# A change to a kernel

A Trainium2 kernel in Tile for eight cores. Each change is traced through the code before it is run; then its result is given, and at the end why.

## The inputs

From the reference program:

~~~python
D_MODEL = 2048
BATCH = 1
SEQ = 256
DEPTH = 1
HEAD_DIM = 128
ATTN_Q_HEADS = 16
ATTN_KV_HEADS = 4
ATTN_GROUP = ATTN_Q_HEADS // ATTN_KV_HEADS
IDX_HEADS = 16
IDX_DIM = 64
TOPK_MAX = 256
Q_BLOCK = 128
RET_HEADS = 8
RET_QK_DIM = 128
RET_V_DIM = 256
RET_CHUNK = 128
ROPE_BASE = 10000.0
D_FF = 4 * D_MODEL
EPS = 1e-6
ATTN_W = ATTN_Q_HEADS * HEAD_DIM
KV_W = ATTN_KV_HEADS * HEAD_DIM
IDX_Q_W = IDX_HEADS * IDX_DIM
RET_QK_W = RET_HEADS * RET_QK_DIM
RET_V_W = RET_HEADS * RET_V_DIM
IN_SPLITS = (ATTN_W, KV_W, KV_W, IDX_Q_W, IDX_DIM, IDX_HEADS,
             RET_QK_W, RET_QK_W, RET_V_W, RET_V_W, D_MODEL, D_MODEL)
D_IN = ATTN_W + 2 * KV_W + IDX_Q_W + IDX_DIM + IDX_HEADS + 2 * RET_QK_W + 2 * RET_V_W + 2 * D_MODEL
kernel_name = "hybrid_dsa_retention_gated_block"
_drawn_inputs = setup_float32
def setup_float32(seed: int = 0) -> dict:
    key = jax.random.key(0)
    ks = jax.random.split(key, 14)
    def w(k, shape, fan_in):
        return jax.random.normal(k, shape, jnp.float32) * fan_in ** -0.5
    def gain(k, shape):
        return 1.0 + 0.02 * jax.random.normal(k, shape, jnp.float32)
    return {
        "x": jax.random.normal(ks[0], (BATCH, SEQ, D_MODEL), jnp.float32),
        "ln1_g": gain(ks[1], (DEPTH, D_MODEL)),
        "w_in": w(ks[2], (DEPTH, D_MODEL, D_IN), D_MODEL),
        "q_norm_g": gain(ks[3], (DEPTH, HEAD_DIM)),
        "k_norm_g": gain(ks[4], (DEPTH, HEAD_DIM)),
        "ret_gn_g": gain(ks[5], (DEPTH, RET_V_W)),
        "ret_gn_b": 0.02 * jax.random.normal(ks[6], (DEPTH, RET_V_W), jnp.float32),
        "w_up_attn": w(ks[7], (DEPTH, ATTN_W, D_MODEL), ATTN_W),
        "w_up_ret": w(ks[8], (DEPTH, RET_V_W, D_MODEL), RET_V_W),
        "w_out": w(ks[9], (DEPTH, D_MODEL, D_MODEL), D_MODEL),
        "ln2_g": gain(ks[10], (DEPTH, D_MODEL)),
        "w_ff1": w(ks[11], (DEPTH, D_MODEL, D_FF), D_MODEL),
        "w_ff2": w(ks[12], (DEPTH, D_FF, D_MODEL), D_FF),
    }
def setup_float32(seed=0):
    import zlib
    import numpy as np
    out = dict(_drawn_inputs(seed))
    spreads = {}
    factors = {'ln1_g': 2.672,
     'q_norm_g': 8.0,
     'k_norm_g': 8.0,
     'ret_gn_g': 8.0,
     'ret_gn_b': 8.0,
     'ln2_g': 9.87}
    for name, (base, spread) in spreads.items():
        noise = np.random.default_rng([zlib.crc32(name.encode()), seed]).standard_normal(out[name].shape)
        drawn = base * np.exp(spread * noise) if base else spread * noise
        out[name] = __import__('jax').numpy.asarray(drawn.astype(out[name].dtype))
    for name, factor in factors.items():
        out[name] = (out[name] * factor).astype(out[name].dtype)
    return out
def setup_inputs():
    return {k: jnp.asarray(v).astype(jnp.bfloat16) for k, v in setup_float32(0).items()}
~~~

## The kernel

This version passes the check below. Lines that stand in the diff are not repeated here, as marked.

~~~python
import numpy as np
from concourse import bass, mybir
BF = mybir.dt.bfloat16
F32 = mybir.dt.float32
ACTF = mybir.ActivationFunctionType
ALU = mybir.AluOpType
AX = mybir.AxisListType
G8 = [list(range(8))]
D = 2048
EPS = 1e-6
NEG = -1e30
O_AQ, O_AK, O_AV, O_IQ, O_IK, O_IW = 0, 2048, 2560, 3072, 4096, 4160
O_RQ, O_RK, O_RV, O_RG, O_GA, O_GB = 4176, 5200, 6224, 8272, 10320, 12368
SCALE = 128 ** -0.5
def input_shard_spec():
    return {}
def _tables():
    pos = np.arange(256, dtype=np.float64)
    inv = 10000.0 ** (-np.arange(0, 128, 2, dtype=np.float64) / 128)
    ang = pos[:, None] * inv[None]
    cs = np.stack([np.cos(ang), np.sin(ang)], 1)
    rot = np.zeros((8, 256, 2, 2, 64), np.float32)
    for h in range(8):
        lg = np.log(1.0 - 2.0 ** (-5.0 - h))
        gq = np.exp(lg * pos)
        gk = np.exp(-lg * pos) * SCALE
        rot[h, :, :, 0] = cs * gq[:, None, None]
        rot[h, :, :, 1] = cs * gk[:, None, None]
# ... lines 29 to 34 stand in the diff
            for i in range(16):
                ca[c, t * 16 + i] = np.where(np.arange(256) <= t * 128 + 16 * c + i, 0.0, NEG)
    return rot, con, ca
def kernel(tc, ins, outs):
    nc = tc.nc
    V, S, P, T, Y = nc.vector, nc.scalar, nc.gpsimd, nc.tensor, nc.sync
    rot_np, con_np, ca_np = _tables()
    rot_d = nc.inline_tensor(rot_np, name="rot_tab")
    con_d = nc.inline_tensor(con_np, name="con_tab")
    ca_d = nc.inline_tensor(ca_np, name="ca_tab")
    pid = nc.partition_id()
    c256 = pid * 256
    c128 = pid * 128
    kvo = (pid // 2) * 128
    x_d = ins["x"][0]
    xv = x_d.rearrange("(t p) d -> p t d", p=128)
    w_in = ins["w_in"][0].rearrange("(k p) n -> p k n", p=128)
    w_ua = ins["w_up_attn"][0].rearrange("(k p) n -> p k n", p=128)
    w_ur = ins["w_up_ret"][0].rearrange("(k p) n -> p k n", p=128)
    w_o = ins["w_out"][0].rearrange("(k p) n -> p k n", p=128)
    w_1 = ins["w_ff1"][0].rearrange("(k p) n -> p k n", p=128)
    w_2 = ins["w_ff2"][0].rearrange("(k p) n -> p k n", p=128)
    out_d = outs[0][0]
    ds = bass.ds
    SYNC = mybir.DependencyInfo(mybir.DependencyClass.Sync, mybir.DependencyReason.DATA)
    hist = []
    def load(out, in_, lag=3, slow=False):
        i = Y.dma_start(out, in_, allow_slow_non_contiguous=slow)
        if len(hist) >= lag:
            tc.add_manual_dep(i.ins, hist[-lag].ins.name, SYNC, reason="bounded loads in flight")
        hist.append(i)
    def ts(out, in0, s1, s2, op0, op1):
        return V.tensor_scalar(out, in0, s1, s2, op0, op1)
    def mul(out, in0, s1):
        return V.tensor_scalar(out, in0, s1, 0.0, ALU.mult, ALU.add)
    with (
        tc.sbuf_pool(name="cst", bufs=1) as cp,
        tc.sbuf_pool(name="agb", bufs=1) as ap,
        tc.sbuf_pool(name="wk", bufs=2) as wk,
        tc.sbuf_pool(name="wgt", bufs=1) as wp,
# ... lines 75 to 81 stand in the diff
        e_a = ap.tile([128, 8, 2, 256], BF, name="e_a")
# ... lines 83 to 90 stand in the diff
        ones = cp.tile([128, 128], F32, name="ones")
        V.memset(ones[:], 1.0)
        onesb = cp.tile([128, 1], BF, name="onesb")
# ... lines 94 to 99 stand in the diff
        wg = wp.tile([128, 16, 256], BF, name="wg", tag="sD")
        for j in range(4):
            load(xt[:, :, j * 512:(j + 1) * 512], xv[:, :, j * 512:(j + 1) * 512], lag=6)
            load(wg[:, j * 4:(j + 1) * 4], w_in[:, j * 4:(j + 1) * 4, ds(O_RG + c256, 256)], lag=6)
        wi = wp.tile([128, 16, 194], BF, name="wi")
        load(wi[:, :, 192:194], w_in[:, :, ds(O_IW + pid * 2, 2)], slow=True, lag=5)
        for j in range(2):
# ... lines 107 to 124 stand in the diff
        for j in range(2):
            ks = slice(j * 8, j * 8 + 8)
            load(wa[:, ks, 0:256], w_in[:, ks, ds(O_AQ + c256, 256)])
            load(wa[:, ks, 256:384], w_in[:, ks, ds(O_AK + kvo, 128)])
# ... lines 129 to 134 stand in the diff
                ks = slice(j * 8, j * 8 + 8)
                load(wab[:, ks, g], w_in[:, ks, ds(o + c256, 256)])
        xo = cp.tile([128, 2, 256], BF, name="xo", tag="c1a")
        load(xo[:], x_d[:, ds(c256, 256)].rearrange("(t p) d -> p t d", p=128))
        g2t = cp.tile([128, 2], BF, name="g2t")
        load(g2t[:], ins["ln2_g"][0][ds(c256, 256)].rearrange("(k p) -> p k", p=128), slow=True)
        wur = wp.tile([128, 16, 256], BF, name="wur", tag="sU")
        wua = wp.tile([128, 16, 256], BF, name="wua", tag="sV")
        wo = wp.tile([128, 16, 256], BF, name="wo")
        for w, d in ((wur, w_ur), (wua, w_ua), (wo, w_o)):
            for j in range(2):
# ... lines 146 to 160 stand in the diff
                    T.transpose(ptx[:, k4, t * 128:(t + 1) * 128], xt[:, t, k * 128:(k + 1) * 128], idb[:])
# ... lines 162 to 167 stand in the diff
                self.ps = [pm.tile([128, 512], F32, name="ps", tag="pm") for _ in range(2)]
                self.w, self.n = w, n
                self.todo = []
                if lo:
                    for j in range(2):
                        self.todo += [(hh, k) for k in range(j * 8, j * 8 + 8)] + [(hl, k) for k in range(j * 8, j * 8 + 8)]
                else:
                    self.todo = [(hh, k) for k in range(16)]
                self.i = 0
            def run(self, cnt):
                for _ in range(cnt):
                    src, k = self.todo[self.i]
                    for t in range(2):
                        T.matmul(self.ps[t][:, 0:self.n], src[:, k, t * 128:(t + 1) * 128], self.w[:, k, 0:self.n],
# ... lines 182 to 194 stand in the diff
            S.activation(junk[:], xt[:, t], ACTF.Square, scale=float(D) ** -0.5, accum_out=ms[:, t:t + 1])
        r = cp.tile([128, 2], F32, name="r")
        ts(ms[:], ms[:], EPS, 0.0, ALU.add, ALU.add)
        P.tensor_tensor(r[:], ms[:], mh[:, 0:2], ALU.pow)
        rh = cp.tile([128, 2], F32, name="rh")
        mul(rh[:], r[:], 0.5)
        rr = cp.tile([128, 2], F32, name="rr")
# ... lines 202 to 207 stand in the diff
        iqk = cp.tile([128, 2, 256], F32, name="iqk", tag="c2a")
# ... lines 209 to 236 stand in the diff
                pl = pa.tile([128, 512], F32, name="pl", tag="pa")
                T.matmul(pl[:, 0:n], iqT[h * 64:(h + 1) * 64, t * 128:(t + 1) * 128], ikT[h * 64:(h + 1) * 64, 0:n], start=True, stop=True)
                if h == 0:
                    ts(sc[:, t, 0:n], pl[:, 0:n], 0.0, iwt[:, t, 0:1], ALU.max, ALU.mult)
                else:
# ... lines 242 to 261 stand in the diff
        for t in range(2):
            xin = psr[t][:, 0:256].rearrange("p (q h d) -> p q h d", q=2, h=2)
            t1 = wk.tile([128, 2, 2, 64], F32, name="rt1", tag="f256", bufs=6)
            t2 = wk.tile([128, 2, 2, 64], F32, name="rt2", tag="f256", bufs=6)
            for h in range(2):
                V.scalar_tensor_tensor(t1[:, :, h], xin[:, :, h], r[:, t:t + 1], rot[:, t, 0], ALU.mult, ALU.mult)
                V.scalar_tensor_tensor(t2[:, :, h], xin[:, :, h], r[:, t:t + 1], rot[:, t, 1], ALU.mult, ALU.mult)
# ... lines 269 to 341 stand in the diff
                T.matmul(pg[:, ct], wab[:, k, g, ct * 128:(ct + 1) * 128], hh[:, k], start=(k == 0), stop=(k == 15))
            tg = wk.tile([128, 256], F32, name="tg", tag="f256", bufs=6)
# ... lines 344 to 350 stand in the diff
                T.transpose(pto[:, f, t * 128:(t + 1) * 128], orb[:, t, f * 128:(f + 1) * 128], idb[:])
# ... lines 352 to 407 stand in the diff
        V.tensor_copy(g2f[:], g2t[:])
        g2h = cp.tile([128, 2], F32, name="g2h")
        mul(g2h[:], g2f[:], 0.5)
# ... lines 411 to 417 stand in the diff
                load(w1[j][:, ks], w_1[:, ks, ds(pid * 1024 + j * 512, 512)])
        mT = [cp.tile([128, 2, 128], BF, name=f"mT{h}") for h in range(2)]
        hs = [slice(0, 128), slice(128, 256)]
        pus = [pm.tile([128, 2, 2, 128], F32, name="pu", tag="pm") for _ in range(2)]
        m1s = [wk.tile([128, 2, 128], F32, name="m1", tag="m1") for _ in range(2)]
        def up(s, h):
            w, e = ((wur, e_r), (wua, e_a))[s]
            for ct in range(2):
# ... lines 426 to 437 stand in the diff
        x2g = [cp.tile([128, 2, 128], BF, name=f"x2g{h}") for h in range(2)]
        for h in range(2):
            px = pm.tile([128, 2, 128], F32, name="px", tag="pm")
            for ct in range(2):
                for k in range(16):
                    T.matmul(px[:, ct], wo[:, k, ct * 128:(ct + 1) * 128], e_m[h][:, k // 2, k % 2], start=(k == 0), stop=(k == 15))
                V.scalar_tensor_tensor(x2g[h][:, ct], px[:, ct], g2h[:, ct:ct + 1], xgT[:, ct, hs[h]], ALU.mult, ALU.add)
            send(e_x[h][:], x2g[h][:], repeat="R p f t -> S p R f t")
            V.scalar_tensor_tensor(x2T[:, :, hs[h]], px[:], 0.5, xoT[:, :, hs[h]], ALU.mult, ALU.add)
        w2 = []
        for j in range(4):
            w2.append(wp.tile([128, 16, 256], BF, name=f"w2_{j}", tag="s" + "DEUV"[j]))
            for q in range(2):
                ks = slice(q * 8, q * 8 + 8)
                load(w2[j][:, ks], w_2[:, j * 16 + q * 8:j * 16 + q * 8 + 8, ds(c256, 256)])
        x2q = cp.tile([128, 2, 256], BF, name="x2q", tag="c1a")
        S.activation(x2q[:], x2T[:], ACTF.Square, scale=float(D) ** -0.5)
        e_h = [wp.tile([128, 8, 8, 128], BF, name=f"e_h{h}", tag="s" + "HC"[h]) for h in range(2)]
        e_oo = ap.tile([128, 2, 8, 256], BF, name="e_oo", tag="e_ro")
        e_o = [e_oo[:, 0], e_oo[:, 1]]
        hT = [cp.tile([128, 8, 128], BF, name=f"hT{h}", tag="c2" + "ed"[h]) for h in range(2)]
        def ff1(h, j):
            pf = pm.tile([128, 4, 128], F32, name="pf", tag="pm")
            for ct in range(4):
                for k in range(16):
                    T.matmul(pf[:, ct], w1[j][:, k, ct * 128:(ct + 1) * 128], e_x[h][:, k // 2, k % 2], start=(k == 0), stop=(k == 15))
            rl_ = wk.tile([128, 4, 128], F32, name="rl_", tag="rl_")
            S.activation(rl_[:], pf[:], ACTF.Relu)
            V.tensor_tensor(hT[h][:, j * 4:(j + 1) * 4], rl_[:], rl_[:], ALU.mult)
        ff1(0, 0)
        pss2 = pa.tile([128, 512], F32, name="pss2", tag="pa")
        for t in range(2):
            for ct in range(2):
                T.matmul(pss2[:, t:t + 1], x2q[:, ct, hs[t]], onesb[:], start=(ct == 0), stop=(ct == 1))
        ssb = cp.tile([128, 2], F32, name="ssb")
        V.tensor_copy(ssb[:], pss2[:, 0:2])
        send(e_s[:], ssb[:], repeat="R p t -> S p R t")
        cc_cm.__exit__(None, None, None)
        cc2_cm = tc.collective(replica_groups=G8, shared_outs=[e_h[0][:], e_h[1][:], e_oo[:]], sems=4)
        cc = cc2_cm.__enter__()
        sem_i[0] = 0
        x2k = cp.tile([128, 2, 256], F32, name="x2k", tag="c2b")
        pxk = pt.tile([128, 2, 256], F32, name="pxk", tag="pt")
        for t in range(2):
            for ct in range(2):
                T.transpose(pxk[:, t, ct * 128:(ct + 1) * 128], x2T[:, ct, hs[t]], idf)
        V.tensor_copy(x2k[:], pxk[:])
        ff1(0, 1)
        send(e_h[0][:], hT[0][:], repeat="R p f t -> S p R f t")
        s2 = cp.tile([128, 2], F32, name="s2")
        V.reduce_sum(s2[:], e_s[:].rearrange("p r t -> p t r"), axis=AX.X)
        r2 = cp.tile([128, 2], F32, name="r2")
        ts(s2[:], s2[:], EPS, 0.0, ALU.add, ALU.add)
        V.reciprocal(r2[:], s2[:])
        ff1(1, 0)
        ff1(1, 1)
        send(e_h[1][:], hT[1][:], repeat="R p f t -> S p R f t")
        for t in range(2):
            pz = pm.tile([128, 256], F32, name="pz", tag="pm")
            for k in range(64):
                T.matmul(pz[:], e_h[t][:, k // 8, k % 8], w2[k // 16][:, k % 16], start=(k == 0), stop=(k == 63))
            ob = cp.tile([128, 256], BF, name=f"ob{t}")
            V.scalar_tensor_tensor(ob[:], pz[:], r2[:, t:t + 1], x2k[:, t], ALU.mult, ALU.add)
            send(e_o[t], ob[:], repeat="R p f -> S p R f")
            Y.dma_start(out_d[t * 128:(t + 1) * 128, :], e_o[t].rearrange("p r f -> p (r f)"))
        cc2_cm.__exit__(None, None, None)
~~~

## The check

Each version is built for the chip and then run in the instruction-level simulator with its race detector on. The run must end, and the outputs must be finite and agree with the reference within bounds. A version can fail by a data race, a semaphore race, a deadlock, NaN or inf, wrong values, a read of memory that it has not written, or a refusal by the build. The simulator fills memory that was never written with NaN and refuses most reads of bytes that still belong to an earlier tile. Tile gives a tile its slot at its first write; tiles of one tag take their slots in the order in which the code first writes them, while other ready work may be reordered; a deadlock over slots is found when the kernel is built.

## Change 1, to the kernel above

~~~diff
--- before.py
+++ after.py
@@ -29,6 +29,11 @@
     s = np.arange(128)
     tri = (s[None, :] >= s[:, None]).astype(np.float32)
     con = np.concatenate([np.eye(128, dtype=np.float32), tri, np.ones((128, 128), np.float32), tri], 1)
+    sel = np.zeros((128, 2, 32), np.float32)
+    for p in range(128):
+        for t in range(2):
+            sel[p, t, t * 16 + p % 16] = 1.0
+    con = np.concatenate([con, sel.reshape(128, 64)], 1)
     ca = np.zeros((8, 32, 256), np.float32)
     for c in range(8):
         for t in range(2):
@@ -75,7 +80,7 @@
         tc.psum_pool(name="pm", bufs=4) as pm,
         tc.psum_pool(name="pt", bufs=2) as pt,
         tc.psum_pool(name="pa", bufs=2) as pa,
-        tc.manual_schedule(engines={mybir.EngineType.PE, mybir.EngineType.SP}),
+        tc.manual_schedule(engines={mybir.EngineType.PE, mybir.EngineType.SP, mybir.EngineType.Activation, mybir.EngineType.DVE, mybir.EngineType.Pool}),
     ):
         e_b = ap.tile([128, 2, 256], BF, name="e_b")
         e_r = ap.tile([128, 8, 2, 256], BF, name="e_r", tag="e_ro")
@@ -83,8 +88,19 @@
         e_m = [ap.tile([128, 8, 2, 128], BF, name=f"e_m{h}") for h in range(2)]
         e_x = [ap.tile([128, 8, 2, 128], BF, name=f"e_x{h}") for h in range(2)]
         e_s = ap.tile([128, 8, 2], F32, name="e_s")
-        rs_o = ap.tile([32, 256], F32, name="rs_o")
+        e_sc = ap.tile([128, 512], F32, name="e_sc")
         sc = ap.tile([128, 2, 256], F32, name="sc")
+        cc_cm = tc.collective(
+            replica_groups=G8,
+            shared_outs=[e_sc[:], e_b[:], e_r[:], e_a[:], e_m[0][:], e_m[1][:], e_x[0][:], e_x[1][:], e_s[:]],
+            sems=12)
+        cc = cc_cm.__enter__()
+        sem_i = [0]
+        def send(dst, src, **kw):
+            sm_ = cc.sems[sem_i[0]]
+            sem_i[0] += 1
+            n = cc.remote_dma_broadcast_einops(dst, src, remote_sem=sm_, **kw)
+            cc.wait_inc(sm_, n, acquire=[dst])
         idb = cp.tile([128, 128], BF, name="idb")
         P.memset(idb[:], 0.0)
         P.affine_select(out=idb[:], in_=idb[:], compare_op=ALU.not_equal, fill=1.0, base=0, pattern=[[-1, 128]], channel_multiplier=1)
@@ -94,6 +110,9 @@
         V.memset(onesb[:], 1.0)
         mh = cp.tile([128, 3], F32, name="mh")
         V.memset(mh[:], -0.5)
+        V.memset(sc[:, 0, 128:256], 0.0)
+        warm = cp.tile([128, 1], F32, name="warm")
+        S.activation(warm[:], mh[:, 0:1], ACTF.Tanh)
         g1r = cp.tile([16, 128], BF, name="g1r")
         S.dma_start(g1r[:], ins["ln1_g"][0].rearrange("(k p) -> k p", p=128))
         xt = wp.tile([128, 2, D], BF, name="xt", tag="sE")
@@ -107,18 +126,8 @@
             ks = slice(j * 8, j * 8 + 8)
             load(wi[:, ks, 0:128], w_in[:, ks, ds(O_IQ + c128, 128)], lag=4)
             load(wi[:, ks, 128:192], w_in[:, ks, O_IK:O_IK + 64], lag=4)
-        con = cp.tile([128, 512], F32, name="con")
+        con = cp.tile([128, 576], F32, name="con")
         load(con[:], con_d[:])
-        wr = wp.tile([128, 16, 512], BF, name="wr", tag="sA")
-        rot = cp.tile([128, 2, 2, 2, 64], F32, name="rot", tag="c4")
-        for j in range(2):
-            ks = slice(j * 8, j * 8 + 8)
-            load(wr[:, ks, 0:128], w_in[:, ks, ds(O_RQ + c128, 128)])
-            load(wr[:, ks, 128:256], w_in[:, ks, ds(O_RK + c128, 128)])
-            load(wr[:, ks, 256:512], w_in[:, ks, ds(O_RV + c256, 256)])
-            load(rot[:, j], rot_d[ds(pid, 1), j * 128:(j + 1) * 128].rearrange("o p a b d -> p (o a) b d"))
-        ca = cp.tile([32, 256], F32, name="ca")
-        load(ca[:], ca_d[ds(pid, 1)].rearrange("o p s -> (o p) s"))
         wa = wp.tile([128, 16, 512], BF, name="wa", tag="sB")
         qkg = cp.tile([128, 2, 128], BF, name="qkg")
         gn = cp.tile([128, 2, 256], BF, name="gn")
@@ -129,6 +138,16 @@
             load(wa[:, ks, 384:512], w_in[:, ks, ds(O_AV + kvo, 128)])
             load(qkg[:, j], ins["q_norm_g" if j == 0 else "k_norm_g"][0].partition_broadcast(128))
             load(gn[:, j], ins["ret_gn_g" if j == 0 else "ret_gn_b"][0][ds(c256, 256)].partition_broadcast(128))
+        ca = cp.tile([32, 256], F32, name="ca")
+        load(ca[:], ca_d[ds(pid, 1)].rearrange("o p s -> (o p) s"))
+        wr = wp.tile([128, 16, 512], BF, name="wr", tag="sA")
+        rot = cp.tile([128, 2, 2, 2, 64], F32, name="rot", tag="c4")
+        for j in range(2):
+            ks = slice(j * 8, j * 8 + 8)
+            load(wr[:, ks, 0:128], w_in[:, ks, ds(O_RQ + c128, 128)])
+            load(wr[:, ks, 128:256], w_in[:, ks, ds(O_RK + c128, 128)])
+            load(wr[:, ks, 256:512], w_in[:, ks, ds(O_RV + c256, 256)])
+            load(rot[:, j], rot_d[ds(pid, 1), j * 128:(j + 1) * 128].rearrange("o p a b d -> p (o a) b d"))
         wab = wp.tile([128, 16, 2, 256], BF, name="wab", tag="sC")
         for g, o in enumerate((O_GA, O_GB)):
             for j in range(2):
@@ -146,15 +165,13 @@
                 ks = slice(j * 8, j * 8 + 8)
                 load(w[:, ks], d[:, ks, ds(c256, 256)])
         g1f = cp.tile([128, 16], F32, name="g1f")
-        V.memset(sc[:], 0.0)
-        V.memset(rs_o[:], 0.0)
         hhl = wp.tile([128, 2, 16, 256], BF, name="hhl", tag="sH")
         hh, hl = hhl[:, 0], hhl[:, 1]
         ptg = pa.tile([128, 16], BF, name="ptg", tag="pa")
         T.transpose(ptg[:], g1r[:], idb[0:16, 0:16])
         V.tensor_copy(g1f[:], ptg[:])
-        def trans_x(kq):
-            ptx = pt.tile([128, 4, 256], BF, name="ptx", tag="pt")
+        ptxs = [pt.tile([128, 4, 256], BF, name="ptx", tag="pt") for _ in range(2)] + [pa.tile([128, 4, 256], BF, name="ptx", tag="pa") for _ in range(2)]
+        for kq, ptx in enumerate(ptxs):
             for k4 in range(4):
                 k = kq * 4 + k4
                 for t in range(2):
@@ -162,6 +179,8 @@
             for k4 in range(4):
                 k = kq * 4 + k4
                 S.activation(hh[:, k], ptx[:, k4], ACTF.Copy, scale=g1f[:, k:k + 1])
+            for k4 in range(4):
+                k = kq * 4 + k4
                 V.scalar_tensor_tensor(hl[:, k], ptx[:, k4], g1f[:, k:k + 1], hh[:, k], ALU.mult, ALU.subtract)
         class Proj:
             def __init__(self, w, n, lo=False):
@@ -182,13 +201,7 @@
                                  start=(self.i == 0), stop=(self.i == len(self.todo) - 1))
                     self.i += 1
         g3 = Proj(wg, 256)
-        trans_x(0)
-        trans_x(1)
-        g3.run(4)
-        trans_x(2)
-        g3.run(4)
-        trans_x(3)
-        g3.run(8)
+        g3.run(16)
         ms = cp.tile([128, 2], F32, name="ms")
         for t in range(2):
             junk = wk.tile([128, D], BF, name="junk", tag="junk", bufs=1)
@@ -202,6 +215,15 @@
         V.tensor_tensor(rr[:], r[:], r[:], ALU.mult)
         idf = con[:, 0:128]
         m3 = con[:, 128:512]
+        sel = con[:, 512:576].rearrange("p (t m) -> p t m", t=2)
+        psg = g3.ps
+        sg = cp.tile([128, 2, 256], F32, name="sg", tag="c2d")
+        for t in range(2):
+            u = wk.tile([128, 256], F32, name="u", tag="f256", bufs=6)
+            v_ = wk.tile([128, 256], F32, name="v_", tag="f256", bufs=6)
+            S.activation(u[:], psg[t][:, 0:256], ACTF.Tanh, scale=rh[:, t:t + 1])
+            S.activation(v_[:], psg[t][:, 0:256], ACTF.Copy, scale=rh[:, t:t + 1])
+            V.scalar_tensor_tensor(sg[:, t], u[:], 1.0, v_[:], ALU.add, ALU.mult)
         g1 = Proj(wi, 194, lo=True)
         g1.run(32)
         psi = g1.ps
@@ -209,28 +231,21 @@
         iwt = cp.tile([128, 2, 2], F32, name="iwt")
         for t in range(2):
             S.activation(iqk[:, t, 0:128], psi[t][:, 0:128], ACTF.Copy)
+            V.tensor_copy(iwt[:, t], psi[t][:, 192:194])
+        for t in range(2):
+            mul(iqk[:, 1 - t, 192:256], psi[1 - t][:, 128:192], r[:, 1 - t:2 - t])
             S.activation(iqk[:, t, 128:192], psi[t][:, 128:192], ACTF.Copy, scale=r[:, t:t + 1])
-            mul(iqk[:, t, 192:256], psi[t][:, 128:192], r[:, t:t + 1])
-            V.tensor_copy(iwt[:, t], psi[t][:, 192:194])
-        psg = g3.ps
-        sg = cp.tile([128, 2, 256], F32, name="sg", tag="c2d")
-        for t in range(2):
-            u = wk.tile([128, 256], F32, name="u", tag="f256", bufs=6)
-            v_ = wk.tile([128, 256], F32, name="v_", tag="f256", bufs=6)
-            S.activation(u[:], psg[t][:, 0:256], ACTF.Tanh, scale=rh[:, t:t + 1])
-            S.activation(v_[:], psg[t][:, 0:256], ACTF.Copy, scale=rh[:, t:t + 1])
-            V.scalar_tensor_tensor(sg[:, t], u[:], 1.0, v_[:], ALU.add, ALU.mult)
-        g2 = Proj(wr, 512)
-        g2.run(4)
+        g4 = Proj(wa, 512)
+        g4.run(2)
         iqT = cp.tile([128, 256], F32, name="iqT", tag="c1b")
         ikT = cp.tile([128, 256], F32, name="ikT")
-        pti = pt.tile([128, 512], F32, name="pti", tag="pt")
-        for t in range(2):
-            T.transpose(pti[:, t * 128:(t + 1) * 128], iqk[:, t, 0:128], idf)
-            T.transpose(pti[:, 256 + t * 128:256 + (t + 1) * 128], iqk[:, t, 128:256], idf)
-        S.activation(iqT[:], pti[:, 0:256], ACTF.Copy)
-        V.tensor_copy(ikT[:], pti[:, 256:512])
-        g2.run(2)
+        pti = [pt.tile([128, 256], F32, name="pti", tag="pt") for _ in range(2)]
+        for q in range(2):
+            for t in range(2):
+                T.transpose(pti[q][:, t * 128:(t + 1) * 128], iqk[:, t, q * 128:(q + 1) * 128], idf)
+        S.activation(iqT[:], pti[0][:], ACTF.Copy)
+        V.tensor_copy(ikT[:], pti[1][:])
+        g4.run(2)
         for t in range(2):
             n = 128 * (t + 1)
             for h in range(2):
@@ -242,20 +257,55 @@
                     tmp = wk.tile([128, 256], F32, name="stmp", tag="f256", bufs=6)
                     ts(tmp[:, 0:n], pl[:, 0:n], 0.0, iwt[:, t, 1:2], ALU.max, ALU.mult)
                     V.tensor_tensor(sc[:, t, 0:n], sc[:, t, 0:n], tmp[:, 0:n], ALU.add)
-        cc_cm = tc.collective(
-            replica_groups=G8,
-            shared_outs=[rs_o[:], e_b[:], e_r[:], e_a[:], e_m[0][:], e_m[1][:], e_x[0][:], e_x[1][:], e_s[:]],
-            shared_ins=[sc[:]], sems=12)
-        cc = cc_cm.__enter__()
-        sem_i = [0]
-        def send(dst, src, **kw):
-            sm_ = cc.sems[sem_i[0]]
-            sem_i[0] += 1
-            n = cc.remote_dma_broadcast_einops(dst, src, remote_sem=sm_, **kw)
-            cc.wait_inc(sm_, n, acquire=[dst], acquire_for_writing=[src] if "reduce" in kw else [])
-        send(rs_o[0:16, 0:128], sc[:, 0, 0:128], reduce="R (S i) f -> S i f", op=ALU.add)
-        send(rs_o[16:32, :], sc[:, 1], reduce="R (S i) f -> S i f", op=ALU.add)
-        g2.run(10)
+        send(e_sc[:], sc[:].rearrange("p t f -> p (t f)"), rearrange="R (S i) f -> S (R i) f")
+        rbc = cp.tile([128, 256], F32, name="rbc", tag="c1b")
+        prb = pa.tile([128, 512], F32, name="prb", tag="pa")
+        for t in range(2):
+            dg = wk.tile([128, 128], F32, name="dg", tag="dg")
+            mul(dg[:], idf, rh[:, t:t + 1])
+            T.matmul(prb[:, t * 128:(t + 1) * 128], ones[:], dg[:], start=True, stop=True)
+        V.tensor_copy(rbc[:], prb[:, 0:256])
+        g4.run(12)
+        psa = g4.ps
+        aqk = cp.tile([128, 2, 3, 128], BF, name="aqk")
+        av = cp.tile([128, 2, 128], BF, name="av")
+        s3 = cp.tile([128, 2, 3], F32, name="s3")
+        rn = cp.tile([128, 2, 3], F32, name="rn")
+        for t in range(2):
+            sq = wk.tile([128, 3, 128], BF, name="sq", tag="sq", bufs=1)
+            for h in range(3):
+                S.activation(sq[:, h], psa[t][:, h * 128:(h + 1) * 128], ACTF.Square, scale=128 ** -0.5, accum_out=s3[:, t, h:h + 1])
+            ts(rn[:, t], s3[:, t], rr[:, t:t + 1], EPS, ALU.mult, ALU.add)
+            P.tensor_tensor(rn[:, t], rn[:, t], mh[:], ALU.pow)
+        for t in range(2):
+            mul(rn[:, t], rn[:, t], r[:, t:t + 1])
+            for h in range(3):
+                V.scalar_tensor_tensor(aqk[:, t, h], psa[t][:, h * 128:(h + 1) * 128], rn[:, t, h:h + 1], qkg[:, h // 2], ALU.mult, ALU.mult)
+            S.activation(av[:, t], psa[t][:, 384:512], ACTF.Copy, scale=r[:, t:t + 1])
+        g2 = Proj(wr, 512)
+        g2.run(2)
+        psw = pa.tile([32, 256], F32, name="psw", tag="pa")
+        for t in range(2):
+            T.matmul(psw[:], sel[:, t], e_sc[:, t * 256:(t + 1) * 256], start=(t == 0), stop=(t == 1))
+        work = cp.tile([32, 256], F32, name="work", tag="c1c")
+        bsel = cp.tile([32, 256], BF, name="bsel")
+        V.tensor_tensor(work[:], psw[:], ca[:], ALU.add)
+        m8 = cp.tile([32, 8], F32, name="m8")
+        for _ in range(8):
+            V.max(m8[:], work[:])
+            V.match_replace(work[:], m8[:], work[:], -3e38)
+        bt = wk.tile([32, 256], F32, name="bt", tag="f256", bufs=6)
+        ts(bt[:], work[:], -2e38, NEG, ALU.is_gt, ALU.mult)
+        V.tensor_tensor(bsel[:], bt[:], ca[:], ALU.add)
+        send(e_b[:], bsel[:], repeat="R (t i) f -> S (R i) t f", sizes={"t": 2})
+        g2.run(6)
+        pta = pt.tile([128, 6, 128], BF, name="pta", tag="pt")
+        for h in range(3):
+            for t in range(2):
+                T.transpose(pta[:, h * 2 + t], aqk[:, t, h], idb[:])
+        aT = cp.tile([128, 3, 256], BF, name="aT")
+        S.activation(aT[:], pta[:].rearrange("p (h t) d -> p h (t d)", h=3), ACTF.Copy)
+        g2.run(8)
         psr = g2.ps
         rqk = cp.tile([128, 2, 2, 2, 64], BF, name="rqk")
         rv = cp.tile([128, 2, 256], BF, name="rv")
@@ -269,73 +319,6 @@
             V.tensor_tensor(rqk[:, t, :, 0], t1[:, :, 0], t2[:, :, 1], ALU.subtract)
             V.tensor_tensor(rqk[:, t, :, 1], t1[:, :, 1], t2[:, :, 0], ALU.add)
             S.activation(rv[:, t], psr[t][:, 256:512], ACTF.Copy, scale=r[:, t:t + 1])
-        work = cp.tile([32, 256], F32, name="work", tag="c1c")
-        bsel = cp.tile([32, 256], BF, name="bsel")
-        V.tensor_tensor(work[:], rs_o[:], ca[:], ALU.add)
-        m8 = cp.tile([32, 8], F32, name="m8")
-        for _ in range(8):
-            V.max(m8[:], work[:])
-            V.match_replace(work[:], m8[:], work[:], -3e38)
-        bt = wk.tile([32, 256], F32, name="bt", tag="f256", bufs=6)
-        ts(bt[:], work[:], -2e38, NEG, ALU.is_gt, ALU.mult)
-        V.tensor_tensor(bsel[:], bt[:], ca[:], ALU.add)
-        send(e_b[:], bsel[:], repeat="R (t i) f -> S (R i) t f", sizes={"t": 2})
-        g4 = Proj(wa, 512)
-        g4.run(4)
-        ptr = pt.tile([128, 4, 128], BF, name="ptr", tag="pt")
-        for q in range(2):
-            for t in range(2):
-                T.transpose(ptr[:, q * 2 + t], rqk[:, t, q].rearrange("p h d -> p (h d)"), idb[:])
-        rT = cp.tile([128, 2, 256], BF, name="rT")
-        S.activation(rT[:], ptr[:].rearrange("p (q t) d -> p q (t d)", q=2), ACTF.Copy)
-        g4.run(2)
-        ptx2 = pt.tile([128, 2, 256], BF, name="ptx2", tag="pt")
-        rbc = cp.tile([128, 256], F32, name="rbc", tag="c1b")
-        prb = pa.tile([128, 512], F32, name="prb", tag="pa")
-        for t in range(2):
-            dg = wk.tile([128, 128], F32, name="dg", tag="dg")
-            mul(dg[:], idf, rh[:, t:t + 1])
-            T.matmul(prb[:, t * 128:(t + 1) * 128], ones[:], dg[:], start=True, stop=True)
-        V.tensor_copy(rbc[:], prb[:, 0:256])
-        pin = pa.tile([128, 512], F32, name="pin", tag="pa")
-        T.matmul(pin[:, 0:256], rT[:, 1, 0:128], rT[:, 0, 0:256], start=True, stop=True)
-        T.matmul(pin[:, 256:384], rT[:, 1, 128:256], rT[:, 0, 128:256], start=True, stop=True)
-        inn = cp.tile([128, 384], BF, name="inn")
-        V.tensor_tensor(inn[:], pin[:, 0:384], m3, ALU.mult)
-        g4.run(4)
-        py = pa.tile([128, 2, 256], F32, name="py", tag="pa")
-        T.matmul(py[:, 0], inn[:, 0:128], rv[:, 0], start=True, stop=True)
-        T.matmul(py[:, 1], inn[:, 128:256], rv[:, 0], start=True, stop=False)
-        T.matmul(py[:, 1], inn[:, 256:384], rv[:, 1], start=False, stop=True)
-        orb = cp.tile([128, 2, 256], BF, name="orb")
-        for t in range(2):
-            st = wk.tile([128, 6], F32, name="st", tag="st")
-            V.bn_stats(st[:], py[:, t])
-            mv = wk.tile([128, 2], F32, name="mv", tag="mv")
-            V.bn_aggr(mv[:], st[:])
-            rsd = wk.tile([128, 1], F32, name="rsd", tag="rsd")
-            ts(mv[:, 1:2], mv[:, 1:2], EPS, 0.0, ALU.add, ALU.add)
-            P.tensor_tensor(rsd[:], mv[:, 1:2], mh[:, 0:1], ALU.pow)
-            yn = wk.tile([128, 256], F32, name="yn", tag="f256", bufs=6)
-            V.scalar_tensor_tensor(yn[:], py[:, t], mv[:, 0:1], gn[:, 0], ALU.subtract, ALU.mult)
-            V.scalar_tensor_tensor(yn[:], yn[:], rsd[:], gn[:, 1], ALU.mult, ALU.add)
-            V.tensor_tensor(orb[:, t], yn[:], sg[:, t], ALU.mult)
-        g4.run(6)
-        psa = g4.ps
-        aqk = cp.tile([128, 2, 3, 128], BF, name="aqk")
-        av = cp.tile([128, 2, 128], BF, name="av")
-        for t in range(2):
-            sq = wk.tile([128, 3, 128], F32, name="sq", tag="sq", bufs=1)
-            S.activation(sq[:], psa[t][:, 0:384].rearrange("p (h d) -> p h d", h=3), ACTF.Square, scale=128 ** -0.5)
-            s3 = wk.tile([128, 3], F32, name="s3", tag="s3")
-            V.reduce_sum(s3[:], sq[:], axis=AX.X)
-            rn = wk.tile([128, 3], F32, name="rn", tag="rn")
-            ts(rn[:], s3[:], rr[:, t:t + 1], EPS, ALU.mult, ALU.add)
-            P.tensor_tensor(rn[:], rn[:], mh[:], ALU.pow)
-            mul(rn[:], rn[:], r[:, t:t + 1])
-            for h in range(3):
-                V.scalar_tensor_tensor(aqk[:, t, h], psa[t][:, h * 128:(h + 1) * 128], rn[:, h:h + 1], qkg[:, h // 2], ALU.mult, ALU.mult)
-            S.activation(av[:, t], psa[t][:, 384:512], ACTF.Copy, scale=r[:, t:t + 1])
         ug = cp.tile([128, 2, 2, 256], F32, name="ug", tag="c4")
         def gate(g, ct, pg):
             for k in range(16):
@@ -344,7 +327,81 @@
             V.tensor_tensor(tg[:], pg[:, ct], rbc[:], ALU.mult)
             S.activation(ug[:, g, ct], tg[:], ACTF.Tanh)
         pg0 = pm.tile([128, 2, 256], F32, name="pg", tag="pm")
+        pg1 = pm.tile([128, 2, 256], F32, name="pg", tag="pm")
+        pr = cp.tile([128, 2, 2, 256], BF, name="pr", tag="c2b")
+        pe = cp.tile([128, 2, 2, 256], BF, name="pe")
+        def score(t):
+            n = 128 * (t + 1)
+            pss = pa.tile([128, 2, 256], F32, name="pss", tag="pa")
+            for h in range(2):
+                T.matmul(pss[:, h, 0:n], aT[:, h, t * 128:(t + 1) * 128], aT[:, 2, 0:n], start=True, stop=False)
+                T.matmul(pss[:, h, 0:n], idb[:], e_b[:, t, 0:n], start=False, stop=True)
+            mx = wk.tile([128, 2], F32, name="mx", tag="mx")
+            V.reduce_max(mx[:], pss[:, :, 0:n], axis=AX.X)
+            nm = wk.tile([128, 2], F32, name="nm", tag="nm")
+            mul(nm[:], mx[:], -SCALE)
+            ls = wk.tile([128, 2], F32, name="ls", tag="ls")
+            for h in range(2):
+                S.activation(pe[:, t, h, 0:n], pss[:, h, 0:n], ACTF.Exp, bias=nm[:, h:h + 1], scale=SCALE, accum_out=ls[:, h:h + 1])
+            rl = wk.tile([128, 2], F32, name="rl", tag="rl")
+            V.reciprocal(rl[:], ls[:])
+            for h in range(2):
+                mul(pr[:, h, t, 0:n], pe[:, t, h, 0:n], rl[:, h:h + 1])
         gate(0, 0, pg0)
+        score(0)
+        score(1)
+        ptr = pt.tile([128, 4, 128], BF, name="ptr", tag="pt")
+        for q in range(2):
+            for t in range(2):
+                T.transpose(ptr[:, q * 2 + t], rqk[:, t, q].rearrange("p h d -> p (h d)"), idb[:])
+        rT = cp.tile([128, 2, 256], BF, name="rT")
+        S.activation(rT[:], ptr[:].rearrange("p (q t) d -> p q (t d)", q=2), ACTF.Copy)
+        gate(0, 1, pg0)
+        pTt = cp.tile([128, 2, 3, 128], BF, name="pTt")
+        oaT = cp.tile([128, 2, 256], BF, name="oaT")
+        for h in range(2):
+            ptp = pt.tile([128, 3, 128], BF, name="ptp", tag="pt")
+            T.transpose(ptp[:, 0], pr[:, h, 0, 0:128], idb[:])
+            T.transpose(ptp[:, 1], pr[:, h, 1, 0:128], idb[:])
+            T.transpose(ptp[:, 2], pr[:, h, 1, 128:256], idb[:])
+            if h == 0:
+                S.activation(pTt[:, h], ptp[:], ACTF.Copy)
+            else:
+                V.tensor_copy(pTt[:, h], ptp[:])
+        pin = pa.tile([128, 512], F32, name="pin", tag="pa")
+        T.matmul(pin[:, 0:256], rT[:, 1, 0:128], rT[:, 0, 0:256], start=True, stop=True)
+        T.matmul(pin[:, 256:384], rT[:, 1, 128:256], rT[:, 0, 128:256], start=True, stop=True)
+        inn = cp.tile([128, 384], BF, name="inn")
+        V.tensor_tensor(inn[:], pin[:, 0:384], m3, ALU.mult)
+        po = pa.tile([128, 2, 256], F32, name="po", tag="pa")
+        for h in range(2):
+            T.matmul(po[:, h, 0:128], av[:, 0], pTt[:, h, 0], start=True, stop=True)
+            T.matmul(po[:, h, 128:256], av[:, 0], pTt[:, h, 1], start=True, stop=False)
+            T.matmul(po[:, h, 128:256], av[:, 1], pTt[:, h, 2], start=False, stop=True)
+        S.activation(oaT[:], po[:], ACTF.Copy)
+        send(e_a[:], oaT[:], repeat="R p f t -> S p R f t")
+        py = pa.tile([128, 2, 256], F32, name="py", tag="pa")
+        T.matmul(py[:, 0], inn[:, 0:128], rv[:, 0], start=True, stop=True)
+        T.matmul(py[:, 1], inn[:, 128:256], rv[:, 0], start=True, stop=False)
+        T.matmul(py[:, 1], inn[:, 256:384], rv[:, 1], start=False, stop=True)
+        orb = cp.tile([128, 2, 256], BF, name="orb")
+        mv = cp.tile([128, 2, 2], F32, name="mv")
+        rsd = cp.tile([128, 2], F32, name="rsd")
+        for t in range(2):
+            st = wk.tile([128, 6], F32, name="st", tag="st")
+            V.bn_stats(st[:], py[:, t])
+            V.bn_aggr(mv[:, t], st[:])
+        ts(rsd[:], mv[:, :, 1], EPS, 0.0, ALU.add, ALU.add)
+        P.tensor_tensor(rsd[:], rsd[:], mh[:, 0:2], ALU.pow)
+        yns = []
+        for t in range(2):
+            yn = wk.tile([128, 256], F32, name="yn", tag="f256", bufs=6)
+            V.scalar_tensor_tensor(yn[:], py[:, t], mv[:, t, 0:1], gn[:, 0], ALU.subtract, ALU.mult)
+            yns.append(yn)
+        for t in range(2):
+            V.scalar_tensor_tensor(yns[t][:], yns[t][:], rsd[:, t:t + 1], gn[:, 1], ALU.mult, ALU.add)
+            V.tensor_tensor(orb[:, t], yns[t][:], sg[:, t], ALU.mult)
+        gate(1, 0, pg1)
         pto = pt.tile([128, 2, 256], BF, name="pto", tag="pt")
         for f in range(2):
             for t in range(2):
@@ -352,56 +409,11 @@
         orT = cp.tile([128, 2, 256], BF, name="orT")
         V.tensor_copy(orT[:], pto[:])
         send(e_r[:], orT[:], repeat="R p f t -> S p R f t")
-        pta = pt.tile([128, 6, 128], BF, name="pta", tag="pt")
-        for h in range(3):
-            for t in range(2):
-                T.transpose(pta[:, h * 2 + t], aqk[:, t, h], idb[:])
-        aT = cp.tile([128, 3, 256], BF, name="aT")
-        S.activation(aT[:], pta[:].rearrange("p (h t) d -> p h (t d)", h=3), ACTF.Copy)
-        gate(0, 1, pg0)
-        pr = cp.tile([128, 2, 2, 256], BF, name="pr", tag="c2b")
-        def score(t, h):
-            n = 128 * (t + 1)
-            pss = pa.tile([128, 512], F32, name="pss", tag="pa")
-            T.matmul(pss[:, 0:n], aT[:, h, t * 128:(t + 1) * 128], aT[:, 2, 0:n], start=True, stop=True)
-            sm = wk.tile([128, 256], F32, name="sm", tag="f256", bufs=6)
-            V.tensor_tensor(sm[:, 0:n], pss[:, 0:n], e_b[:, t, 0:n], ALU.add)
-            mx = wk.tile([128, 1], F32, name="mx", tag="mx")
-            V.reduce_max(mx[:], sm[:, 0:n], axis=AX.X)
-            nm = wk.tile([128, 1], F32, name="nm", tag="nm")
-            mul(nm[:], mx[:], -SCALE)
-            ls = wk.tile([128, 1], F32, name="ls", tag="ls")
-            pe = wk.tile([128, 256], F32, name="pe", tag="f256", bufs=6)
-            S.activation(pe[:, 0:n], sm[:, 0:n], ACTF.Exp, bias=nm[:], scale=SCALE, accum_out=ls[:])
-            rl = wk.tile([128, 1], F32, name="rl", tag="rl")
-            V.reciprocal(rl[:], ls[:])
-            mul(pr[:, h, t, 0:n], pe[:, 0:n], rl[:])
-        pg1 = pm.tile([128, 2, 256], F32, name="pg", tag="pm")
-        for h in range(2):
-            for t in range(2):
-                score(t, h)
-        gate(1, 0, pg1)
-        pTt = cp.tile([128, 2, 3, 128], BF, name="pTt")
-        po = pa.tile([128, 2, 256], F32, name="po", tag="pa")
-        oaT = cp.tile([128, 2, 256], BF, name="oaT")
-        def ptrans(h):
-            ptp = pt.tile([128, 3, 128], BF, name="ptp", tag="pt")
-            T.transpose(ptp[:, 0], pr[:, h, 0, 0:128], idb[:])
-            T.transpose(ptp[:, 1], pr[:, h, 1, 0:128], idb[:])
-            T.transpose(ptp[:, 2], pr[:, h, 1, 128:256], idb[:])
-            S.activation(pTt[:, h], ptp[:], ACTF.Copy)
-        ptrans(0)
         gate(1, 1, pg1)
-        ptrans(1)
+        ptx2 = pt.tile([128, 2, 256], BF, name="ptx2", tag="pt")
         for f in range(2):
             for t in range(2):
                 T.transpose(ptx2[:, f, t * 128:(t + 1) * 128], xo[:, t, f * 128:(f + 1) * 128], idb[:])
-        for h in range(2):
-            T.matmul(po[:, h, 0:128], av[:, 0], pTt[:, h, 0], start=True, stop=True)
-            T.matmul(po[:, h, 128:256], av[:, 0], pTt[:, h, 1], start=True, stop=False)
-            T.matmul(po[:, h, 128:256], av[:, 1], pTt[:, h, 2], start=False, stop=True)
-        V.tensor_copy(oaT[:], po[:])
-        send(e_a[:], oaT[:], repeat="R p f t -> S p R f t")
         xoT = cp.tile([128, 2, 256], F32, name="xoT")
         V.tensor_copy(xoT[:], ptx2[:])
         g2f = cp.tile([128, 2], F32, name="g2f")
@@ -411,7 +423,7 @@
         xgT = cp.tile([128, 2, 256], F32, name="xgT")
         for ct in range(2):
             mul(xgT[:, ct], xoT[:, ct], g2f[:, ct:ct + 1])
-        w1 = [wp.tile([128, 16, 512], BF, name=f"w1_{j}", tag="s" + "AB"[j]) for j in range(2)]
+        w1 = [wp.tile([128, 16, 512], BF, name=f"w1_{j}", tag="s" + "BA"[j]) for j in range(2)]
         for j in range(2):
             for q in range(4):
                 ks = slice(q * 4, q * 4 + 4)
@@ -426,12 +438,12 @@
                 for k in range(16):
                     T.matmul(pus[h][:, s, ct], w[:, k, ct * 128:(ct + 1) * 128], e[:, k // 2, k % 2, hs[h]], start=(k == 0), stop=(k == 15))
         for h in range(2):
+            up(1, h)
+            V.scalar_tensor_tensor(m1s[h][:], ug[:, 0, :, hs[h]], 1.0, pus[h][:, 1], ALU.add, ALU.mult)
+        for h in range(2):
             up(0, h)
-            V.scalar_tensor_tensor(m1s[h][:], ug[:, 1, :, hs[h]], 1.0, pus[h][:, 0], ALU.add, ALU.mult)
-        for h in range(2):
-            up(1, h)
             m2 = wk.tile([128, 2, 128], F32, name="m2", tag="f256", bufs=6)
-            V.scalar_tensor_tensor(m2[:], ug[:, 0, :, hs[h]], 1.0, pus[h][:, 1], ALU.add, ALU.mult)
+            V.scalar_tensor_tensor(m2[:], ug[:, 1, :, hs[h]], 1.0, pus[h][:, 0], ALU.add, ALU.mult)
             V.tensor_tensor(mT[h][:], m1s[h][:], m2[:], ALU.add)
             send(e_m[h][:], mT[h][:], repeat="R p f t -> S p R f t")
         x2T = cp.tile([128, 2, 256], F32, name="x2T", tag="c2a")
~~~

### Trace

1. Hunks in order.
- Tables: `con` grows from 512 to 576 columns by `sel`.
- `manual_schedule` now also lists Activation, DVE and Pool.
- `rs_o` (1024 B) becomes `e_sc` (2048 B); the collective opens before the first compute, without `shared_ins`; `send` loses `acquire_for_writing`.
- `sc` memset shrinks to `sc[:, 0, 128:256]`; `warm` is new.
- Loads: `wr`, `rot` and `ca` move behind `wa`.
- `trans_x` becomes four `ptx` tiles, two in `pt` and two in `pa`.
- `sg` moves up; the `iqk` writes are crossed; `pti` splits in two.
- The score send becomes an exchange into `e_sc`, with `psw` summed on TensorE.
- The `g4` block goes before `g2`; `s3`, `rn`, `mv` and `rsd` move to `cp`; `sq` becomes BF; `pe` is a new `cp` tile.
- `score` adds the mask by matmul, both heads in one bank.
- `po`/`e_a` go ahead of `py`/`e_r`; the `up` order swaps; `w1` tags become "BA".

2. Does `sel` sum the right rows? The exchange `"R (S i) f -> S (R i) f"` splits 128 partitions into S=8, i=16; core c receives at partition R*16+i the row 16c+i of rank R. `sel[p, t, t*16 + p % 16] = 1` sums p = i, 16+i, ..., 112+i. For t=0, i=0: p = 0, 16, ..., 112 into `psw` row 0. For t=1, i=15: p = 15, ..., 127 into row 31. `ca[c, t*16+i]` uses the same row. The second matmul has `start=False`, so both add into [32, 256]; `sel[:, 0]` has zero columns 16 to 31. The indices agree.

3. Is all of `sc` written before the send? Row t=0 has n=128, so columns 0:128 come from `ts`, and 128:256 from the memset. Row t=1 has n=256. No NaN can reach `psw` through a zero weight.

4. Are the crossed `iqk` writes complete? At t=0: V writes `iqk[:, 1, 192:256]` with `r[:, 1:2]`, S writes `iqk[:, 0, 128:192]` with `r[:, 0:1]`. At t=1 the indices swap. All four pieces are written before the transposes.

5. PSUM slots with every engine in written order. `pa`, 2 slots: `ptg`, `ptx`, `ptx`, four `pl`, `prb`, `psw`, two `pss`, `pin`, `po`, `py`, `pss2`. The second `ptx` of `pa` needs `ptg` freed by `V.tensor_copy(g1f[:], ptg[:])`, which is written ahead. `pt`: `ptx`, `ptx`, `pti`, `pti`, `pta`, `ptr`, `ptp`, `ptp`, `pto`, `ptx2`, `pxk`; each reader is written before the tile two later is first written. `pm`, 4 slots: g3 two, g1 two, g4 on g3's (freed by `sg`), g2 on g1's (freed by `iqk`, `iwt`), `pg` pair on g4's (freed by `aqk`, `av`), `pus` on g2's. No engine waits for a reader written behind it.

6. Could SBUF tags deadlock? `rbc` shares `c1b` with `iqT`, whose last readers are the `pl` matmuls, ahead of `prb` on TensorE. `ug` takes `c4` from `rot`, whose reads stand before the first gate. `w1_0` takes `sB` from `wa`, `w1_1` takes `sA` from `wr`; SP blocks there only until g4 and g2 end, and earlier loads are already issued. This closes.

7. `score`: two heads share one bank. For h=0 the group starts and stops before h=1's start clears bits; the Trainium skill's PSUM page says the start clears bits and not data, so h=0 stands. `idb` times `e_b` adds 0, -1e30 or about -2e30, all finite in BF. `V.reduce_max` over [128, 2, n] yields [128, 2]. `accum_out` is F32. For t=0 only 0:128 of `pe` and `pr` is written and read. Pool touches only `rn`, `rsd` and other SBUF tiles.

8. Semaphores: sends in the first collective are e_sc, e_b, e_a, e_r, two e_m, two e_x, e_s: 9 of 12, each on its own. `up(1, h)` still pairs `e_a`, `wua`, `ug[:, 0]`, and `up(0, h)` the others; the sum is the same.

9. Space. Large tiles fill most of a partition, so bytes are added up (per partition, small tiles padded to 32).
- `ap`: `e_b` 1024, `e_ro` 8192, `e_a` 8192, `e_m` 8192, `e_x` 8192, `e_s` 64, `e_sc` 2048, `sc` 2048 = 37952.
- `wp`: sA, sB, sC, sH at 16384 = 65536; sD, sE, sU, sV, `wo` at 8192 = 40960; `wi` 6208; together 112704.
- `wk`: f256 6144, `junk` 4096, `sq` 768, `dg` 1024, `m1` 2048, `rl_` 4096, small ones 320 = 18496.
- `cp`: `idb` 256, `ones` 512, `g1r` 256, `con` 2304, `qkg` 512, `gn` 1024, `ca` 1024, c4 4096 (`ug`), c1a 1024, c2d 2048, c2a 2048, c1b 1024, `ikT` 1024, `aqk` 1536, `av` 512, `work` 1024, `bsel` 512, `aT` 1536, `rqk` 1024, `rv` 1024, c2b 2048, `pe` 2048, `rT` 1024, `pTt` 1536, `oaT` 1024, `inn` 768, `orb` 1024, `orT` 1024, `xoT` 2048, `xgT` 2048, `mT` 1024, `x2g` 1024, c2e 2048, `ob` 1024 = 44032; small ones 672; 44704.
Total 37952 + 112704 + 18496 + 44704 = 213856.

10. What is the limit? The Trainium skill's SBUF page gives 224 KiB active less a 16 KiB descriptor scratch, about 208 KiB, or 212992 B. The new total is 864 B above it. The version before: `ap` 36928; `cp` less 256 of `con`, 2048 of `pe` and five small tiles (160) = 42240; `wk` with `sq` 1536 and four more small tags = 19520; with 112704 that is 211392, which is 1600 B below. The old kernel fits this limit, so the count does not contradict it. Growth: `e_sc` +1024, `pe` +2048, `con` +256, `cp` small +160, `wk` -1024, net +2464, more than the 1600 left.

11. Does padding decide it? Unpadded, the small tiles total well under the 992 B plus 64 counted; they hold over 350 B (`g1f` 64, `e_s` apart, `mv`, `rsd`, `s3`, `rn`, `m8` and pairs of wk tags). The total stays above 213200, still beyond 212992. All pools are open together, and the sharing tags are already counted at their maximum.

12. Weighing: indices, slots, semaphores and values hold as traced. The one place that does not close is space, which would show at the build on every schedule: the forecast is a refusal for lack of SBUF. The uncertainty is the word "about" before 208 KiB. Should it fit, the riskiest new access is the `psw` read of `e_sc`, closed by `cc.wait_inc(sm_, n, acquire=[dst])`.

Verdict before the run: the build refuses it (chance of passing: 40 in 100).

### Result

The version was refused by the build.

~~~text
ValueError: Not enough space for pool "wgt" with 110.0625 kb per partition, max_allocated=0 in MemoryType.SB. There was 109.0625 kb per partition left
Pool allocated at kernel.py:90
~~~

## Trying a fix

Steps 9 and 10 found it: "wgt" needs 110.0625 kb (112704 B), 109.0625 kb remain, so 1024 B lack, where step 10 counted 864. Giving `pe` (2048 B) the tag `c2a` suffices, since it is used only between `iqk` and `x2T`.

~~~diff
--- before.py
+++ after.py
@@ -330,5 +330,5 @@
         pg1 = pm.tile([128, 2, 256], F32, name="pg", tag="pm")
         pr = cp.tile([128, 2, 2, 256], BF, name="pr", tag="c2b")
-        pe = cp.tile([128, 2, 2, 256], BF, name="pe")
+        pe = cp.tile([128, 2, 2, 256], BF, name="pe", tag="c2a")
         def score(t):
             n = 128 * (t + 1)
~~~

All three tiles of `c2a` take 2048 B, so the sharing frees 2048 B against 1024 missing and leaves 1024. The transposes read `iqk` before the first `Exp` writes `pe`; the last `mul` into `pr` reads `pe` before `x2T` is written, so the slot closes no cycle. The remaining risk is a fault behind the refusal: the early collective, the fully written order of five engines, or top-k ties moved by the `psw` sum. Chance of passing: 77 in 100.

The patched version passed the check.

The pass confirms that the three tiles of `c2a` can share one slot and that the early collective and five written orders hold in the simulator; the patched version was not run on a chip. The patch cures the fault, since it takes 2048 B out of `cst`. No part of the change is given up: the score matmuls already follow the `iqk` transposes on TensorE, and `x2T` needs results computed from `pe`.

## Why change 1 failed

The rule comes from the build: pools open together share what a partition has, so growth in one can leave too little for another. `wgt`, the last SBUF pool in the `with`, had not grown. Earlier, `rs_o` took half the bytes of `e_sc`, and `pe` used the shared tag `f256`, and that version fitted. The 2464 B of growth less the 1024 B that the message shows missing gives the 1440 B that were spare before the change.

On a chip. The build refuses this version, so no program exists and nothing reaches a chip.

The trace in hindsight. The forecast was right, and for the right cause. Steps 9 and 10 decided it: the byte sum of 213856 and the 2464 B of growth both recount exactly. The limit was not exact. Step 10 took "about 208 KiB" from the Trainium skill's SBUF page as 212992 B; the message's figures and the sum in step 9 imply 212832 B, so 160 B more are reserved or uncounted, and nothing printed says where.

The refusal settles the doubt in step 12 about the word "about". The patched version's pass agrees with steps 2 to 8 on indices, slots and semaphores, whose lines it keeps apart from the tag of `pe`.

To carry over. When a change to a nearly full kernel adds or enlarges tiles in any SBUF pool, raises a `bufs` count or moves scratch out of a shared tag, add up in bytes every SBUF pool that is open together, since the refusal may name a later pool that did not grow.
